# Hybrid attention layer with cross attention and a routed mixture of experts

A Trainium2 kernel in raw Bass, and a series of changes to it. Each change is traced through the code, then its result is given.

Five engine programs run side by side in one block and are ordered only by semaphores. In the attention part every use of a PSUM bank is a numbered entry of `JOB`: PE fills bank n % 8 and increments `filled`, and ACT or DVE empties it and increments `evacuated`, for which PE waits before the bank's next fill. Sync streams weight groups and later expert chunks through the 12 slots of `ring`. The expert part runs `pair(p)` on PE, ACT and DVE, two expert steps per trip: gather rows, gate and up matmuls into `gate_ps` and `up_ps`, activation into `hbuf`, transposes through `tr_ps`, the down matmul, and a `scatter` that adds `ysb` through `SgT` into four accumulator banks. Counting semaphores such as `gu_read`, `h_ready`, `sgT_sb` and `y_sb` order the steps.

## The inputs

The reference program's inputs, by name, type and shape:

~~~text
x: float32 [1, 256, 1024]
mem: float32 [1, 256, 1024]
w_in: float32 [1, 1024, 3080]
b_forget: float32 [1, 8]
w_mix_out: float32 [1, 1024, 1024]
rel_bias: float32 [32, 8]
ln1_g: float32 [1, 1024]
ln1_b: float32 [1, 1024]
w_cq: float32 [1, 1024, 1024]
w_ck: float32 [1, 1024, 1024]
w_cv: float32 [1, 1024, 1024]
w_co: float32 [1, 1024, 1024]
ln2_g: float32 [1, 1024]
ln2_b: float32 [1, 1024]
w_router: float32 [1, 1024, 32]
b_router: float32 [1, 32]
w_gate_up: float32 [1, 32, 1024, 2048]
b_gate_up: float32 [1, 32, 2048]
w_down: float32 [1, 32, 1024, 1024]
b_down: float32 [1, 32, 1024]
ln3_g: float32 [1, 1024]
ln3_b: float32 [1, 1024]
~~~

## The kernel

This version passes the check below. Parts that the changes do not touch are left out, as marked.

~~~python
import math
from contextlib import ExitStack
import numpy as np
import concourse.bass as bass
from concourse import mybir
P = 128
D = 1024
T = 256
TT = T // P
KD = D // P
HD = 64
NFOX = 8
NMOBA = 8
NH = NFOX + NMOBA
FW = NFOX * HD
NMEM = 256
NCH = 4
CHD = D // NCH
NE = 32
F = D
TOPK = 4
LIMIT = 7.0
SW_ALPHA = 1.702
ALPHA = 2.0 ** 0.25
EPS = 1e-5
NEG = -1e30
HALF = 512
CAP = 64
NBUCKETS, MAXDIST = 32, 128
XB = T // CAP - 1
NQ = NE * XB
MAXX = (T * TOPK) // CAP
NSTEP = NE + MAXX + 2
C_ID = 0
C_AID = C_ID + P
C_TRI = C_AID + P
C_ONE = C_TRI + P
C_STR = C_ONE + P
C_SEL = C_STR + P
C_MASK = C_SEL + P
# ... lines 41 to 43 left out
C_EID = C_IO32 + NE
C_BLK = C_EID + 1
C_EPS = C_BLK + 1
NCONST = C_EPS + 1
GROUPS = ["qf", "kf", "vf", "qm", "km", "vm", "ck0", "ck1", "cv0", "cv1",
          "wo0", "wo1", "cq0", "cq1", "co0", "co1"]
GSLOTS = 6
CH = 12
GUC = 8
def t5_bucket(n):
    exact = NBUCKETS // 2
    if n < exact:
        return n
    big = exact + int(np.float32(math.log(n / exact)) / np.float32(math.log(MAXDIST / exact)) * (NBUCKETS - exact))
    return min(big, NBUCKETS - 1)
# ... lines 59 to 82 left out
def prefix_jobs():
# ... lines 84 to 87 left out
    for g in ("km", "vm", "ck0", "ck1", "cv0", "cv1"):
        order += [(g, 0), (g, 1)]
    for s in range(NH + 3):
        if s < NH:
            order += ([("nc", s)] if s < NFOX else []) + [("qk", s)]
        if 0 <= s - 2 < NH:
            order += [("pt", s - 2)]
        if 0 <= s - 3 < NH and (s - 3) % 2 == 0:
            order += [("o", (s - 3) // 2)]
    order += [("wo0", 0), ("wo1", 0), ("wo0", 1), ("wo1", 1)]
# ... lines 98 to 111 left out
def hybrid_layer(nc, x, mem, w_in, b_forget, w_mix_out, rel_bias, ln1_g, ln1_b, w_cq, w_ck, w_cv, w_co,
# ... lines 113 to 115 left out
    ALU = mybir.AluOpType
    ACT = mybir.ActivationFunctionType
    AX = mybir.AxisListType.X
    JOB = prefix_jobs()
    NJOB = len(JOB)
    ctx = ExitStack()
    with ctx:
        ctx.enter_context(nc.allow_non_contiguous_dma("rows of weights, skewed and broadcast rows"))
        def sb(name, shape, dt=f32):
            return ctx.enter_context(nc.sbuf_tensor(name, shape, dt))
        def sem(name):
            return ctx.enter_context(nc.semaphore(name))
        ring = sb("ring", [P, CH, 2048])
        K = sb("K", [P, NCONST])
# ... lines 130 to 132 left out
        reg_c = sb("reg_c", [P, KD, T])
        reg_q = sb("reg_q", [P, 4096])
        reg_k = sb("reg_k", [P, 2048])
        reg_v = sb("reg_v", [P, TT, D])
        kcT = sb("kcT", [P, KD, NMEM])
        vc = sb("vc", [P, 2, D])
        L = sb("L", [P, 4, 512])
        PT = sb("PT", [P, 2, 512])
# ... lines 141 to 143 left out
        bf = sb("bf", [NFOX, 1])
        rel1 = sb("rel1", [NBUCKETS + 1, NMOBA])
        c8 = sb("c8", [P, 3 * P])
        ccol = sb("ccol", [P, TT, NFOX])
        negmax = sb("negmax", [P, NH + NCH, TT])
        psums = sb("psums", [P, NH + NCH, TT])
        rsums = sb("rsums", [P, NH + NCH, TT])
        stats = sb("stats", [P, 3, TT, 2, 6])
        mv = sb("mv", [P, 3, TT, 2])
# ... lines 153 to 160 left out
        M = sb("M", [P, TT, NE])
        E = sb("E", [P, TT, NE])
        gsum = sb("gsum", [P, TT, 2])
        RK = sb("RK", [P, TT, NSTEP])
        GT = sb("GT", [P, TT, NSTEP])
        SEL = sb("SEL", [P, NSTEP])
        cand = sb("cand", [NQ, 4])
        Pq = sb("Pq", [NQ, MAXX])
        ctl = sb("ctl", [1, MAXX + 1], i32)
        lng = reg_q[:, 2048:3072]
        lnb = reg_q[:, 3072:4096]
        t5row = L[0:NMOBA, 0, 0:3 * P]
        after = L[:, :, :].rearrange("p a b -> p (a b)")
        rep = after[:, 0:384].rearrange("p (j t q) -> p j t q", j=2, t=TT)
        repT = after[0:NQ, 384:896].rearrange("p (j t) -> p j t", j=2)
        S = after[:, 896:1152].rearrange("p (t c) -> p t c", t=TT)
        Sg = after[:, 1152:1408].rearrange("p (t c) -> p t c", t=TT)
        SgT = after[:, 1408:1664]
        bsel = after[:, 1664:1792].rearrange("p (i c) -> p i c", i=2)
        fz = PT[0:NFOX, :, :].rearrange("p a b -> p (a b)").rearrange("p (i t) -> p i t", i=4)
# ... lines 181 to 183 left out
        x2 = mem_nat
        qpad = reg_q[:, :].rearrange("p (i e t) -> p i e t", i=NH // 2, e=2)
        kT = reg_k[:, :].rearrange("p (i t) -> p i t", i=NH // 2)
        qcT = reg_q[:, 0:2048].rearrange("p (i t) -> p i t", i=KD)
        xgT = reg_q[:, 0:1024].rearrange("p (k c) -> p k c", k=KD)
        hT = reg_q[:, 1024:1536]
        bgu = kcT[:, :, :].rearrange("p k m -> p (k m)")
        bdn = vc[:, 0, :]
        ysb = vc[:, 1, :]
        Xg = reg_k[:, 0:1024]
        gbuf = reg_k[:, 1024:1536]
# ... lines 195 to 200 left out
        bank = [ctx.enter_context(nc.psum_tensor(f"bank{b}", [P, HALF], f32)) for b in range(8)]
        gate_ps, up_ps, xy_ps, tr_ps = bank[0], bank[1], bank[2], bank[3]
        acc = [[bank[4], bank[5]], [bank[6], bank[7]]]
        t5_dram = nc.dram_tensor("t5_rows", (NMOBA, 3 * P), f32).ap()
        filled = [sem(f"filled{b}") for b in range(8)]
        evacuated = [sem(f"evacuated{b}") for b in range(8)]
        const_in = sem("const_in")
        x_in = sem("x_in")
        mem_in = sem("mem_in")
        wf_in = sem("wf_in")
        rel_in = sem("rel_in")
        rel_one = sem("rel_one")
        lncol_in = sem("lncol_in")
        ln_in = [sem(f"ln{i}_in") for i in range(3)]
        router_in = sem("router_in")
        bgu_in = sem("bgu_in")
        bdn_in = sem("bdn_in")
        t5_stored = sem("t5_stored")
        t5_in = sem("t5_in")
        group_in = [sem(f"group_in{s}") for s in range(GSLOTS)]
        zeroed = sem("zeroed")
        q_zeroed = sem("q_zeroed")
        dve_step = sem("dve_step")
        act_step = sem("act_step")
        fz_ready = sem("fz_ready")
        fl_ready = sem("fl_ready")
        logits_max = sem("logits_max")
        exp_done = sem("exp_done")
        rsum_ready = sem("rsum_ready")
        probs_ready = sem("probs_ready")
        pv_done = sem("pv_done")
        c8_ready = sem("c8_ready")
        var_ready = sem("var_ready")
        std_ready = sem("std_ready")
        xhat_ready = sem("xhat_ready")
        gained = sem("gained")
        ln_out = sem("ln_out")
        ntop_ready = sem("ntop_ready")
        gexp_ready = sem("gexp_ready")
# ... lines 240 to 243 left out
        tables_ready = sem("tables_ready")
        moe_zeroed = sem("moe_zeroed")
        chunk_in = [sem(f"chunk_in{c}") for c in range(CH)]
        chunks_used = sem("chunks_used")
# ... lines 248 to 253 left out
        xgTa_sb, xgTb_sb = sem("xgTa_sb"), sem("xgTb_sb")
        gu_done, gu_read = sem("gu_done"), sem("gu_read")
        g_ready, sig_ready, gs_ready, h_ready = sem("g_ready"), sem("sig_ready"), sem("gs_ready"), sem("h_ready")
        hT_done, hT_sb = sem("hT_done"), sem("hT_sb")
        y_done, y_sb = sem("y_done"), sem("y_sb")
        sgT_done, sgT_sb = sem("sgT_done"), sem("sgT_sb")
        scattered = sem("scattered")
        stored = sem("stored")
        def wait_bank(eng, name):
            n = JOB[name]
            if n >= 8:
                eng.wait_ge(evacuated[n % 8], n // 8)
        def wait_filled(eng, name):
            n = JOB[name]
            eng.wait_ge(filled[n % 8], n // 8 + 1)
        def wait_evacuated(eng, name):
            n = JOB[name]
            eng.wait_ge(evacuated[n % 8], n // 8 + 1)
        def B(name):
            return bank[JOB[name] % 8]
        def fill(ins, name):
            ins.then_inc(filled[JOB[name] % 8], 1)
        def evac(ins, name):
            ins.then_inc(evacuated[JOB[name] % 8], 1)
        def group_tile(g):
            s = GROUPS.index(g) % GSLOTS
            return ring[:, 2 * s:2 * s + 2, :].rearrange("p a (b n) -> p (a b) n", n=HALF)
        def wait_group(eng, g):
            n = GROUPS.index(g)
            eng.wait_ge(group_in[n % GSLOTS], 16 * (n // GSLOTS + 1))
        FOX_BASE = {"qf": 0, "kf": FW, "vf": 2 * FW}
        MOBA_BASE = 3 * FW + NFOX
        MOBA = {"qm": MOBA_BASE, "km": MOBA_BASE + FW, "vm": MOBA_BASE + 2 * FW}
        def group_source(g):
            if g in FOX_BASE or g in MOBA:
                c = FOX_BASE[g] if g in FOX_BASE else MOBA[g]
                w = w_in[0][:, c:c + FW]
            else:
                w = {"ck": w_ck, "cv": w_cv, "wo": w_mix_out, "cq": w_cq, "co": w_co}[g[:2]][0]
                w = w[:, int(g[2]) * HALF:(int(g[2]) + 1) * HALF]
            return w.rearrange("(k p) n -> p k n", p=P)
        def chunk_source(e, c):
            if c < GUC:
                w = w_gate_up[0][bass.ds(e, 1), c * P:(c + 1) * P, :]
                return w.rearrange("o p n -> (o p) n")
            w = w_down[0][bass.ds(e, 1), (c - GUC) * 2 * P:(c - GUC + 1) * 2 * P, :]
            return w.rearrange("o (j p) n -> p (o j) n", p=P)
        def chunk_tile(c):
            return ring[:, c, :] if c < GUC else ring[:, c, :].rearrange("p (j n) -> p j n", j=2)
        block = ctx.enter_context(nc.Block())
        @block.sync
        def _(sp):
            for n, g in enumerate(GROUPS):
                if n >= GSLOTS:
                    wait_filled(sp, (GROUPS[n - GSLOTS], 1))
                sp.dma_start(group_tile(g), group_source(g)).then_inc(group_in[n % GSLOTS], 16)
            def load_chunk(e, c):
                sp.dma_start(chunk_tile(c), chunk_source(e, c)).then_inc(chunk_in[c], 16)
            for n in range(len(GROUPS) - GSLOTS, len(GROUPS)):
                wait_filled(sp, (GROUPS[n], 1))
                for c in (2 * (n % GSLOTS), 2 * (n % GSLOTS) + 1):
                    load_chunk(0, c)
            def wait_used(c, n):
                if c == GUC - 1:
                    sp.wait_ge(gu_done, n)
                elif c == CH - 1:
                    sp.wait_ge(y_done, n)
                else:
                    counted = c + 1 if c < GUC else c
                    sp.wait_ge(chunks_used, n * (CH - 2) + (counted - (CH - 2)))
            with sp.Fori(1, NE) as n:
                for c in range(CH):
                    wait_used(c, n)
                    load_chunk(n, c)
            sp.wait_ge(tables_ready, 1)
            pairs = sp.value_load(ctl[0:1, MAXX:MAXX + 1], min_val=0, max_val=MAXX // 2)
            with sp.If(pairs > 0):
                with sp.Fori(0, pairs * 2) as m:
                    e = sp.value_load(ctl[0:1, bass.ds(m, 1)], min_val=0, max_val=NE - 1)
                    for c in range(CH):
                        wait_used(c, m + NE)
                        load_chunk(e, c)
            for tt in range(TT):
                sp.wait_ge(ln_out, 2 * TT + tt + 1)
                sp.dma_start(out[0, tt * P:(tt + 1) * P, :], x_nat[:, tt, :]).then_inc(stored, 16)
            sp.wait_ge(stored, 16 * TT)
        @block.gpsimd
        def _(pool):
            nc.gpsimd.memset(c8[:, :], 0.0)
            nc.gpsimd.memset(RK[:, :, :], 0.0)
            nc.gpsimd.memset(GT[:, :, :], 0.0)
            nc.gpsimd.memset(SEL[:, :], 0.0).then_inc(zeroed, 1)
            def normalise(h, wid):
                pool.wait_ge(rsum_ready, h + 1)
                for tt, (a, b) in enumerate(wid):
                    last = nc.gpsimd.tensor_scalar(L[:, h % 4, a:b], L[:, h % 4, a:b],
                                                   rsums[:, h, tt:tt + 1], None, ALU.mult)
                last.then_inc(probs_ready, 1)
            def ln_bias(i, dst):
                pool.wait_ge(ln_in[i], 32)
                for tt in range(TT):
                    pool.wait_ge(gained, TT * i + tt + 1)
                    nc.gpsimd.tensor_tensor(dst[:, tt, :], dst[:, tt, :], lnb[:, :], ALU.add).then_inc(ln_out, 1)
            for h in range(NH):
                normalise(h, [(0, P), (P, 3 * P)])
            ln_bias(0, x1)
            for h in range(NH, NH + NCH):
                normalise(h, [(0, 256), (256, 512)])
            wait_filled(pool, ("co", NCH - 1))
            nc.gpsimd.memset(bgu, 0.0)
            nc.gpsimd.memset(SgT, 0.0)
            nc.gpsimd.memset(vc[:, :, :], 0.0).then_inc(moe_zeroed, 1)
            ln_bias(1, x2)
        @block.scalar
        def _(act):
            steps = [0]
            def chain(ins):
                steps[0] += 1
                ins.then_inc(act_step, 1)
                act.wait_ge(act_step, steps[0])
            act.dma_start(x_nat[:, :, :], x[0].rearrange("(t p) d -> p t d", p=P)).then_inc(x_in, 16)
            act.dma_start(K[:, :], consts).then_inc(const_in, 16)
            act.dma_start(mem_nat, mem[0].rearrange("(t p) d -> p t d", p=P)).then_inc(mem_in, 16)
            act.dma_start(wf[:, :, :], w_in[0][:, 3 * FW:3 * FW + NFOX].rearrange("(k p) n -> p k n", p=P)).then_inc(wf_in, 16)
            act.dma_start(bf[:, :], b_forget[0].rearrange("(h o) -> h o", o=1)).then_inc(wf_in, 16)
            act.wait_ge(rel_one, 1)
            act.dma_start(rel1[0:NBUCKETS, :], rel_bias).then_inc(rel_in, 16)
            for i, v in enumerate((ln1_g, ln1_b, ln2_g, ln2_b)):
                act.dma_start(lncol[:, i, :], v[0].rearrange("(k p) -> p k", p=P)).then_inc(lncol_in, 16)
            act.dma_start(wr[:, :, :], w_router[0].rearrange("(k p) n -> p k n", p=P)).then_inc(router_in, 16)
            act.dma_start(brow[:, :], b_router.to_broadcast([P, NE])).then_inc(router_in, 16)
            def load_ln(i, g, b):
                act.dma_start(lng[:, :], g.to_broadcast([P, D])).then_inc(ln_in[i], 16)
                act.dma_start(lnb[:, :], b.to_broadcast([P, D])).then_inc(ln_in[i], 16)
            def copy(name, dst, src=None, scale=1.0):
                wait_filled(act, name)
                evac(nc.scalar.activation(dst, B(name)[:, :] if src is None else src, ACT.Copy, scale=scale), name)
            def copy_q(name, i, scale):
                wait_filled(act, name)
                v = B(name)[:, :].rearrange("p (i t) -> p i t", i=2)
                nc.scalar.activation(qpad[0:64, i:i + 2, 0, :], v[0:64], ACT.Copy, scale=scale)
                evac(nc.scalar.activation(qpad[64:128, i:i + 2, 1, :], v[64:128], ACT.Copy, scale=scale), name)
            for j in (0, 2):
                copy(("xT", j), reg_b[:, 2 * j:2 * j + 2, :], B(("xT", j))[:, :].rearrange("p (a t) -> p a t", a=2))
# ... lines 398 to 415 left out
            for g in range(2):
                for i in range(2):
                    copy((f"cv{g}", i), vc[:, i, g * HALF:(g + 1) * HALF])
            def exps(h, wid, src=None):
                act.wait_ge(logits_max, h + 1)
                for tt, (a, b) in enumerate(wid):
                    s = L[:, h % 4, a:b] if src is None else src[:, a:b]
                    last = nc.scalar.activation(L[:, h % 4, a:b], s, ACT.Exp, bias=negmax[:, h, tt:tt + 1],
                                                accum_out=psums[:, h, tt:tt + 1])
                return last
            for s in range(NH + 3):
                if s < NH:
                    exps(s, [(0, P), (P, 3 * P)]).then_inc(exp_done, 1)
                if 0 <= s - 2 < NH:
                    h = s - 2
                    if h >= 2:
# ... lines 432 to 435 left out
                    copy(("pt", h), PT[:, h % 2, 0:3 * P], B(("pt", h))[:, 0:3 * P])
                if 0 <= s - 3 < NH and (s - 3) % 2 == 1:
                    i = (s - 3) // 2
                    copy(("o", i), reg_c[:, i, :], B(("o", i))[:, 0:T])
            wait_filled(act, ("qk", NH - 1))
            load_ln(0, ln1_g, ln1_b)
            def std(i, tt):
                act.wait_ge(var_ready, TT * i + tt + 1)
                nc.scalar.activation(rstd[:, i, tt, 0:1], mv[:, i, tt, 1:2], ACT.Sqrt,
                                     bias=K[:, C_EPS:C_EPS + 1]).then_inc(std_ready, 1)
            def xT_copies(tag, i):
                for k in range(0, KD, 2):
                    name = (tag, k)
                    wait_filled(act, name)
                    evac(nc.scalar.activation(reg_b[:, k, :], B(name)[:, 0:T], ACT.Identity,
                                              scale=lncol[:, i, k:k + 1], bias=lncol[:, i + 1, k:k + 1]), name)
# ... lines 452 to 459 left out
            for s in range(NCH + 2):
                if s < NCH:
                    h = NH + s
                    last = exps(h, [(0, 256), (256, 512)], B(("cqk", s)))
                    evac(last, ("cqk", s))
# ... lines 465 to 469 left out
                if 0 <= s - 2 < NCH:
                    h = s - 2
                    copy(("co", h), reg_c[:, 2 * h:2 * h + 2, :], B(("co", h))[:, :].rearrange("p (a t) -> p a t", a=2))
            act.wait_ge(moe_zeroed, 1)
            act.dma_start(bgu[0:NE, :], b_gate_up[0]).then_inc(bgu_in, 16)
            act.dma_start(bdn[0:NE, :], b_down[0]).then_inc(bdn_in, 16)
            for tt in range(TT):
                std(1, tt)
# ... lines 478 to 484 left out
            def evac_xg(half, m):
                act.wait_ge((xg0_done, xg1_done)[half], m)
                nc.scalar.activation(Xg[:, half * HALF:(half + 1) * HALF], (xy_ps, tr_ps)[half][:, :],
                                     ACT.Copy).then_inc((xg0_sb, xg1_sb)[half], 1)
            def evac_xgT(half, m):
                act.wait_ge((xgTa_done, xgTb_done)[half], m)
                nc.scalar.activation(xgT[:, 4 * half:4 * half + 4, :],
                                     (xy_ps, tr_ps)[half][:, :].rearrange("p (k c) -> p k c", k=4),
                                     ACT.Copy).then_inc((xgTa_sb, xgTb_sb)[half], 1)
# ... lines 494 to 497 left out
            def pair(p):
                for i in range(2):
                    act.wait_ge(g_ready, p * 2 + (i + 1))
                    nc.scalar.activation(sig, gbuf, ACT.Sigmoid, scale=SW_ALPHA).then_inc(sig_ready, 1)
                    if i == 0:
                        act.wait_ge(sgT_done, p + 1)
                        act.wait_ge(scattered, p + 1)
                        nc.scalar.activation(SgT[:, :], tr_ps[:, 0:T], ACT.Copy).then_inc(sgT_sb, 1)
                    else:
                        evac_xg(0, p + 2)
                        evac_xg(1, p + 2)
                    act.wait_ge(hT_done, p * 2 + (i + 1))
                    nc.scalar.activation(hT, tr_ps[:, :], ACT.Copy).then_inc(hT_sb, 1)
                    if i == 1:
                        evac_xgT(0, p + 2)
                        evac_xgT(1, p + 2)
            with act.Fori(0, NE // 2) as p:
                pair(p)
            act.wait_ge(tables_ready, 1)
            extra = act.value_load(ctl[0:1, MAXX:MAXX + 1], min_val=0, max_val=MAXX // 2)
            with act.If(extra > 0):
                with act.Fori(NE // 2, extra + NE // 2) as p:
                    pair(p)
            for tt in range(TT):
                std(2, tt)
        @block.vector
        def _(dve):
            steps = [0]
            def chain(ins):
                steps[0] += 1
                ins.then_inc(dve_step, 1)
                dve.wait_ge(dve_step, steps[0])
            def copy(name, dst, src=None):
                wait_filled(dve, name)
                evac(nc.vector.tensor_copy(dst, B(name)[:, :] if src is None else src), name)
            def two(name):
                return B(name)[:, :].rearrange("p (a t) -> p a t", a=2)
            nc.vector.memset(rel1[:, :], 1.0).then_inc(rel_one, 1)
            nc.vector.memset(qpad[64:128, :, 0, :], 0.0)
            nc.vector.memset(qpad[0:64, :, 1, :], 0.0).then_inc(q_zeroed, 1)
            for j in (1, 3):
                copy(("xT", j), reg_b[:, 2 * j:2 * j + 2, :], two(("xT", j)))
            for j in (1, 3):
                copy(("mT", j), reg_c[:, 2 * j:2 * j + 2, :], two(("mT", j)))
            wait_filled(dve, ("f", 0))
            dve.wait_ge(wf_in, 32)
            evac(nc.vector.tensor_scalar(fz[:, 0, :], B(("f", 0))[0:NFOX, 0:T], bf[:, 0:1], None, ALU.add), ("f", 0))
            wait_evacuated(dve, ("f", 0))
            nc.vector.scalar_tensor_tensor(out=fz[:, 1, :], in0=fz[:, 0, :], scalar=-1.0, in1=fz[:, 0, :],
                                           op0=ALU.mult, op1=ALU.max).then_inc(fz_ready, 1)
            dve.wait_ge(fl_ready, 1)
            chain(nc.vector.scalar_tensor_tensor(out=fz[:, 2, :], in0=fz[:, 0, :], scalar=0.0, in1=fz[:, 3, :],
                                                 op0=ALU.min, op1=ALU.subtract))
            dve.wait_ge(const_in, 16)
            dve.wait_ge(zeroed, 1)
            chain(nc.vector.tensor_tensor_scan(c8[0:NFOX, P:3 * P], K[0:NFOX, C_ONE:C_ONE + 1].to_broadcast([NFOX, T]),
                                               fz[:, 2, :], 0.0, ALU.mult, ALU.add))
# ... lines 555 to 567 left out
            def inverse_sums(h):
                dve.wait_ge(exp_done, h + 1)
                nc.vector.reciprocal(rsums[:, h, :], psums[:, h, :]).then_inc(rsum_ready, 1)
            wait_evacuated(dve, ("cT", 0))
            dve.wait_ge(t5_in, 16)
            for h in range(NH + 1):
                if h < NH:
                    if h < NFOX:
                        name = ("nc", h)
# ... lines 577 to 617 left out
            def xT_copies(tag, i):
                dve.wait_ge(lncol_in, 64)
                for k in range(1, KD, 2):
                    name = (tag, k)
                    wait_filled(dve, name)
                    evac(nc.vector.tensor_scalar(reg_b[:, k, :], B(name)[:, 0:T], lncol[:, i, k:k + 1],
                                                 lncol[:, i + 1, k:k + 1], ALU.mult, ALU.add), name)
            def gain(i, dst, tag):
                dve.wait_ge(ln_in[i], 32)
                for tt in range(TT):
                    nc.vector.tensor_tensor(dst[:, tt, :], dst[:, tt, :], lng[:, :], ALU.mult).then_inc(gained, 1)
            wait_filled(dve, ("o", NH // 2 - 1))
            residual(0, x_nat, x1, ("wo0", "wo1"))
            xT_copies("x1T", 0)
# ... lines 632 to 637 left out
            for h in range(NCH + 1):
                if h < NCH:
                    name = ("cqk", h)
                    wait_filled(dve, name)
                    if h >= 0:
                        prev = ("pt", NH - 4 + h)
                        wait_filled(dve, prev)
                    nc.vector.tensor_reduce(out=negmax[:, NH + h, :], in_=two(name), op=ALU.max, axis=AX,
                                            negate=True).then_inc(logits_max, 1)
                if h >= 1:
                    dve.wait_ge(evacuated[JOB[("cqk", h - 1)] % 8], JOB[("cqk", h - 1)] // 8 + 1)
                    nc.vector.reciprocal(rsums[:, NH + h - 1, :], psums[:, NH + h - 1, :]).then_inc(rsum_ready, 1)
            dve.wait_ge(ln_out, TT)
            residual(1, x1, x2, ("co0", "co1"))
# ... lines 652 to 724 left out
            def places(dst, p, gates):
                for i in range(2):
                    for tt in range(TT):
                        rk = RK[:, tt, bass.ds(p * 2 + i, 1)]
                        if gates:
                            last = nc.vector.tensor_scalar(dst[:, tt, i * CAP:(i + 1) * CAP], io64, rk,
                                                           GT[:, tt, bass.ds(p * 2 + i, 1)], ALU.is_equal, ALU.mult)
                        else:
                            last = nc.vector.tensor_scalar(dst[:, tt, i * CAP:(i + 1) * CAP], io64, rk, None, ALU.is_equal)
                return last
            def select(i, step):
                nc.vector.tensor_copy(bsel[:, i, :], SEL[:, bass.ds(step, 1)].to_broadcast([P, CAP])).then_inc(bsel_ready, 1)
            places(S, 0, False).then_inc(s_ready, 1)
            for i in range(2):
                select(i, i)
            places(Sg, 0, True).then_inc(sg_ready, 1)
            def pair(p):
                for i in range(2):
                    n1 = p * 2 + (i + 1)
                    dve.wait_ge(gu_done, n1)
                    nc.vector.tensor_scalar(gbuf, gate_ps[:, :], LIMIT, None, ALU.min).then_inc(g_ready, 1)
                    nc.vector.tensor_scalar(ubuf, up_ps[:, :], LIMIT, -LIMIT, ALU.min, ALU.max).then_inc(gu_read, 1)
                    select(i, p * 2 + (i + 2))
                    dve.wait_ge(sig_ready, n1)
                    dve.wait_ge(g_ready, n1)
                    nc.vector.tensor_tensor(gs, gbuf, sig, ALU.mult).then_inc(gs_ready, 1)
                    dve.wait_ge(gs_ready, n1)
                    dve.wait_ge(gu_read, n1)
                    nc.vector.scalar_tensor_tensor(out=hbuf, in0=ubuf, scalar=1.0, in1=gs,
                                                   op0=ALU.add, op1=ALU.mult).then_inc(h_ready, 1)
                    if i == 0:
                        places(S, p + 1, False).then_inc(s_ready, 1)
                    else:
                        places(Sg, p + 1, True).then_inc(sg_ready, 1)
                    dve.wait_ge(y_done, n1)
                    rows = slice(i * CAP, (i + 1) * CAP)
                    nc.vector.tensor_copy(ysb[rows, 0:HALF], xy_ps[0:CAP, :])
                    nc.vector.tensor_copy(ysb[rows, HALF:D], xy_ps[CAP:P, :]).then_inc(y_sb, 1)
            with dve.Fori(0, NE // 2) as p:
                pair(p)
            extra = dve.value_load(ctl[0:1, MAXX:MAXX + 1], min_val=0, max_val=MAXX // 2)
            with dve.If(extra > 0):
                with dve.Fori(NE // 2, extra + NE // 2) as p:
                    pair(p)
            dve.wait_ge(scattered, extra + (NE // 2 + 1))
            for tt in range(TT):
                for half in range(2):
# ... lines 772 to 785 left out
        def _(pe):
# ... lines 787 to 800 left out
            wait_bank(pe, ("t5", 0))
            fill(mm(B(("t5", 0))[0:NMOBA, 0:3 * P], rel1[:, :], K[0:NBUCKETS + 1, C_T5:C_T5 + 3 * P],
                    start=True, stop=True), ("t5", 0))
            pe.wait_ge(wf_in, 32)
# ... lines 805 to 811 left out
            def columns_out(g, src):
                w = group_tile(g)
                wait_group(pe, g)
                for j in range(2):
                    name = (g, j)
                    wait_bank(pe, name)
                    for a in range(2):
                        c = (2 * j + a) * P
                        for k in range(KD):
                            last = mm(B(name)[:, a * T:(a + 1) * T], w[:, k, c:c + P], src[:, k, :],
                                      start=(k == 0), stop=(k == KD - 1))
                    fill(last, name)
            def tokens_out(g, src, tt):
                w = group_tile(g)
                wait_group(pe, g)
                name = (g, tt)
                wait_bank(pe, name)
                for k in range(KD):
                    last = mm(B(name)[:, :], src[:, k, tt * P:(tt + 1) * P], w[:, k, :],
                              start=(k == 0), stop=(k == KD - 1))
                fill(last, name)
# ... lines 833 to 837 left out
            name = ("cT", 0)
            pe.wait_ge(c8_ready, 1)
            wait_bank(pe, name)
            for tt in range(TT):
                last = nc.tensor.transpose(B(name)[:, tt * P:(tt + 1) * P], c8[:, P + tt * P:P + (tt + 1) * P], ident)
            fill(last, name)
            columns_out("km", reg_b)
            for tt in range(TT):
                tokens_out("vm", reg_b, tt)
            for j in range(4):
                wait_evacuated(pe, ("mT", j))
            columns_out("ck0", reg_c)
            columns_out("ck1", reg_c)
            for tt in range(TT):
                tokens_out("cv0", reg_c, tt)
            for tt in range(TT):
                tokens_out("cv1", reg_c, tt)
            pe.wait_ge(q_zeroed, 1)
            for g in ("qf", "kf", "qm", "km", "vf", "vm"):
                for j in range(2):
                    wait_evacuated(pe, (g, j))
            for s in range(NH + 3):
                if s < NH:
                    h = s
                    if h < NFOX:
                        name = ("nc", h)
                        wait_bank(pe, name)
                        fill(mm(B(name)[:, 0:3 * P], ident[:, h:h + 1].to_broadcast([P, P]), c8[:, :],
                                start=True, stop=True), name)
                    name = ("qk", h)
                    wait_bank(pe, name)
                    i, e = h // 2, h % 2
                    mm(B(name)[:, 0:P], qpad[:, i, e, 0:P], kT[:, i, 0:P], start=True, stop=True)
                    fill(mm(B(name)[:, P:3 * P], qpad[:, i, e, P:T], kT[:, i, :], start=True, stop=True), name)
                if 0 <= s - 2 < NH:
                    h = s - 2
                    name = ("pt", h)
# ... lines 875 to 878 left out
                    fill(last, name)
                if 0 <= s - 3 < NH:
                    h = s - 3
                    i, e = h // 2, h % 2
# ... lines 883 to 892 left out
                    else:
                        last.then_inc(pv_done, 1)
            for i in range(NH // 2):
                wait_evacuated(pe, ("o", i))
            for tt in range(TT):
                for g in ("wo0", "wo1"):
                    tokens_out(g, reg_c, tt)
            def transposes(tag, src, i):
                for tt in range(TT):
                    pe.wait_ge(xhat_ready, TT * i + tt + 1)
                for k in range(KD):
                    name = (tag, k)
                    wait_bank(pe, name)
                    for tt in range(TT):
                        last = nc.tensor.transpose(B(name)[:, tt * P:(tt + 1) * P], src[:, tt, k * P:(k + 1) * P], ident)
                    fill(last, name)
                for k in range(KD):
                    wait_evacuated(pe, (tag, k))
# ... lines 911 to 916 left out
            for s in range(NCH + 2):
# ... lines 918 to 925 left out
                if 0 <= s - 1 < NCH:
                    h = s - 1
                    name = ("cpt", h)
                    wait_bank(pe, name)
                    pe.wait_ge(probs_ready, NH + h + 1)
                    for m in range(2):
                        for tt in range(TT):
# ... lines 933 to 935 left out
                if 0 <= s - 2 < NCH:
# ... lines 937 to 940 left out
                    for a in range(2):
                        for m in range(2):
                            last = mm(B(name)[:, a * T:(a + 1) * T], vc[:, m, h * CHD + a * P:h * CHD + (a + 1) * P],
                                      PT[:, h % 2, m * T:(m + 1) * T], start=(m == 0), stop=(m == 1))
                    fill(last, name)
# ... lines 946 to 980 left out
            wait_evacuated(pe, ("tabT", 1))
            ov = B(name)
            for j in range(2):
                for tt in range(TT):
                    c = (2 * j + tt) * MAXX
                    mm(ov[:, c:c + MAXX], repT[:, j, tt * P:(tt + 1) * P], Pq[:, :], start=True, stop=True)
            mm(ov[:, 4 * MAXX:5 * MAXX], K[0:NQ, C_SEL:C_SEL + P], Pq[:, :], start=True, stop=True)
            mm(ov[0:1, 5 * MAXX:6 * MAXX], K[0:NQ, C_EID:C_EID + 1], Pq[:, :], start=True, stop=True)
            fill(mm(ov[0:1, 6 * MAXX:6 * MAXX + 1], K[0:NQ, C_ONE:C_ONE + 1], cand[:, 1:2], start=True, stop=True), name)
            pe.wait_ge(moe_zeroed, 1)
            pe.wait_ge(bgu_in, 16)
            for b in range(8):
                last_job = max(n for n in JOB.values() if n % 8 == b)
                if last_job == JOB[("over", 0)]:
                    pe.wait_ge(tables_ready, 1)
                else:
                    pe.wait_ge(evacuated[b], last_job // 8 + 1)
            def gather(m):
                pe.wait_ge(s_ready, m)
                for half in range(2):
                    dst = (xy_ps, tr_ps)[half]
                    for tt in range(TT):
                        last = mm(dst[:, :], S[:, tt, :], x2[:, tt, half * HALF:(half + 1) * HALF],
                                  start=(tt == 0), stop=(tt == TT - 1))
                    last.then_inc((xg0_done, xg1_done)[half], 1)
            def transpose_xg(half, m):
                pe.wait_ge((xg0_sb, xg1_sb)[half], m)
                for j in range(4):
                    k = 4 * half + j
                    last = nc.tensor.transpose((xy_ps, tr_ps)[half][:, j * P:(j + 1) * P], Xg[:, k * P:(k + 1) * P], ident)
                last.then_inc((xgTa_done, xgTb_done)[half], 1)
            pe.wait_ge(ln_out, 2 * TT)
            gather(1)
            for tt in range(TT):
                for half in range(2):
                    mm(acc[tt][half][:, :], K[:, C_AID:C_AID + P], x2[:, tt, half * HALF:(half + 1) * HALF],
                       start=True, stop=False, skip_group_check=True)
            for half in range(2):
                transpose_xg(half, 1)
            pe.wait_ge(bdn_in, 16)
            for tt in range(TT):
                for half in range(2):
                    mm(acc[tt][half][:, :], repT[:, 1, tt * P:(tt + 1) * P], bdn[0:NQ, half * HALF:(half + 1) * HALF],
                       start=False, stop=False, skip_group_check=True)
            def scatter():
                for tt in range(TT):
                    for half in range(2):
                        last = mm(acc[tt][half][:, :], SgT[:, tt * P:(tt + 1) * P], ysb[:, half * HALF:(half + 1) * HALF],
                                  start=False, stop=False, skip_group_check=True)
                last.then_inc(scattered, 1)
            def gate_up(p, i):
                n = p * 2 + i
                pe.wait_ge(gu_read, n)
                pe.wait_ge(bsel_ready, n + 1)
                for ps, c0 in ((gate_ps, 0), (up_ps, F)):
                    for half in range(2):
                        c = c0 + half * HALF
                        mm(ps[half * CAP:(half + 1) * CAP, :], bsel[:, i, :], bgu[:, c:c + HALF], start=True, stop=False)
                if i == 0:
                    pe.wait_ge(xgTa_sb, p + 1)
                for k in range(KD):
                    if i == 0 and k == KD // 2:
                        pe.wait_ge(xgTb_sb, p + 1)
                    pe.wait_ge(chunk_in[k], n * 16 + 16)
                    for ps, c0 in ((gate_ps, 0), (up_ps, F)):
                        for half in range(2):
                            c = c0 + half * HALF
                            last = mm(ps[half * CAP:(half + 1) * CAP, :], xgT[:, k, i * CAP:(i + 1) * CAP],
                                      ring[:, k, c:c + HALF], start=False, stop=(k == KD - 1))
                    if k < KD - 1:
                        last.then_inc(chunks_used, 1)
                last.then_inc(gu_done, 1)
            def transpose_h(n1):
                pe.wait_ge(h_ready, n1)
                for j in range(4):
                    last = nc.tensor.transpose(tr_ps[:, j * P:(j + 1) * P], hbuf[:, j * P:(j + 1) * P], ident)
                last.then_inc(hT_done, 1)
            def down(p, n, ks):
                for k in ks:
                    c, j = GUC + k // 2, k % 2
                    if j == 0:
                        pe.wait_ge(chunk_in[c], n * 16 + 16)
                    w = chunk_tile(c)
                    a = (k % 4) * P + (k // 4) * CAP
                    for half in range(2):
                        last = mm(xy_ps[half * CAP:(half + 1) * CAP, :], hT[:, a:a + CAP],
                                  w[:, j, half * HALF:(half + 1) * HALF], start=(k == 0), stop=(k == KD - 1))
                    if j and k < KD - 1:
                        last.then_inc(chunks_used, 1)
                if k == KD - 1:
                    last.then_inc(y_done, 1)
            def pair(p):
                gate_up(p, 0)
                pe.wait_ge(y_sb, p * 2)
                pe.wait_ge(sgT_sb, p)
                scatter()
                pe.wait_ge(sg_ready, p + 1)
                pe.wait_ge(xgTb_sb, p + 1)
                for tt in range(TT):
                    last = nc.tensor.transpose(tr_ps[:, tt * P:(tt + 1) * P], Sg[:, tt, :], ident)
                last.then_inc(sgT_done, 1)
                pe.wait_ge(sgT_sb, p + 1)
                transpose_h(p * 2 + 1)
                pe.wait_ge(hT_sb, p * 2 + 1)
                down(p, p * 2, range(KD))
                gate_up(p, 1)
                pe.wait_ge(y_sb, p * 2 + 1)
                gather(p + 2)
                pe.wait_ge(xg1_sb, p + 2)
                transpose_h(p * 2 + 2)
                transpose_xg(0, p + 2)
                pe.wait_ge(hT_sb, p * 2 + 2)
                pe.wait_ge(xgTa_sb, p + 2)
                down(p, p * 2 + 1, range(KD // 2))
                transpose_xg(1, p + 2)
                down(p, p * 2 + 1, range(KD // 2, KD))
            with pe.Fori(0, NE // 2) as p:
                pair(p)
            pe.wait_ge(tables_ready, 1)
            extra = pe.value_load(ctl[0:1, MAXX:MAXX + 1], min_val=0, max_val=MAXX // 2)
            with pe.If(extra > 0):
                with pe.Fori(NE // 2, extra + NE // 2) as p:
                    pair(p)
            pe.wait_ge(y_sb, extra * 2 + NE)
            pe.wait_ge(sgT_sb, extra + NE // 2)
            scatter()
INS = ["x", "mem", "w_in", "b_forget", "w_mix_out", "rel_bias", "ln1_g", "ln1_b", "w_cq", "w_ck", "w_cv", "w_co",
       "ln2_g", "ln2_b", "w_router", "b_router", "w_gate_up", "b_gate_up", "w_down", "b_down", "ln3_g", "ln3_b"]
def kernel(**inputs):
    import concourse.bacc as bacc
    from concourse.bass_utils import run_bass_kernel_spmd
    nc = bacc.Bacc("TRN2", target_bir_lowering=False, num_devices=1)
    arrays = {f"in_{n}": np.ascontiguousarray(inputs[n]) for n in INS}
    arrays["in_consts"] = constants()
    args = [nc.dram_tensor(n, a.shape, mybir.dt.from_np(a.dtype), kind="ExternalInput").ap() for n, a in arrays.items()]
    out = nc.dram_tensor("out", (1, T, D), mybir.dt.float32, kind="ExternalOutput").ap()
    hybrid_layer(nc, *args, out)
    r = run_bass_kernel_spmd(nc, [arrays], core_ids=[0])
    return r.results[0]["out"]
~~~

## The check

Each version is built for the chip and then run in the instruction-level simulator with its race detector on. The run must end, and the outputs must be finite and agree with the reference within bounds. A version can fail by a data race (a PSUM bank conflict among them), a semaphore race, a deadlock, NaN or inf, wrong values, a read of memory that it has not written, or a refusal by the build. The simulator fills memory that was never written with NaN and refuses most reads of bytes that still belong to an earlier tile.

## Change 1, to the kernel above

~~~diff
--- before.py
+++ after.py
@@ -852,7 +852,6 @@
                 tokens_out("cv0", reg_c, tt)
             for tt in range(TT):
                 tokens_out("cv1", reg_c, tt)
-            pe.wait_ge(q_zeroed, 1)
             for g in ("qf", "kf", "qm", "km", "vf", "vm"):
                 for j in range(2):
                     wait_evacuated(pe, (g, j))
~~~

The change removes PE's wait on `q_zeroed` that stood before the loop of ("qk", h) matmuls; DVE still zeroes the halves of `qpad` and increments the semaphore. Two things are to be checked: whether both DVE memsets of `qpad` are ordered before PE's first ("qk", 0) matmul by a wait that remains, and whether ACT's `copy_q` writes touch only bytes outside those memsets.

DVE issues the two `qpad` memsets and after them the copies of ("xT", 1), ("xT", 3), ("mT", 1) and ("mT", 3). PE runs `wait_evacuated(pe, ("mT", j))` for j from 0 to 3 before `columns_out("ck0", reg_c)`, which stands ahead of every ("qk", h) matmul. The count n // 8 + 1 on a bank needs job n's own evacuation, because `wait_bank` holds back the bank's next fill. For j = 3 that is DVE's fourth copy after the memsets. DVE's queue is strict FIFO, and both memsets stand ahead of that copy, so its increment, for which PE waits, covers them. The zeros are in SBUF before PE reads `qpad`.

`copy_q` writes `qpad[0:64, i:i + 2, 0, :]` and `qpad[64:128, i:i + 2, 1, :]`. The memsets cover `qpad[64:128, :, 0, :]` and `qpad[0:64, :, 1, :]`. In each half of the third index ACT and DVE hold opposite 64 partitions, so they share no byte. PE's waits for ("qf", j) and ("qm", j) still stand before the first matmul.

Verdict: it passes the check.

Result: the version passed the check.

## Change 2, to the kernel above

~~~diff
--- before.py
+++ after.py
@@ -361,8 +361,9 @@
                 normalise(h, [(0, 256), (256, 512)])
             wait_filled(pool, ("co", NCH - 1))
             nc.gpsimd.memset(bgu, 0.0)
-            nc.gpsimd.memset(SgT, 0.0)
-            nc.gpsimd.memset(vc[:, :, :], 0.0).then_inc(moe_zeroed, 1)
+            nc.gpsimd.memset(bdn, 0.0).then_inc(moe_zeroed, 1)
+            nc.gpsimd.memset(SgT, 0.0).then_inc(sgT_sb, 1)
+            nc.gpsimd.memset(ysb, 0.0).then_inc(y_sb, 1)
             ln_bias(1, x2)
         @block.scalar
         def _(act):
@@ -749,7 +750,7 @@
                     dve.wait_ge(g_ready, n1)
                     nc.vector.tensor_tensor(gs, gbuf, sig, ALU.mult).then_inc(gs_ready, 1)
                     dve.wait_ge(gs_ready, n1)
-                    dve.wait_ge(gu_read, n1)
+                    dve.wait_ge(gu_read, p * 2 + (i + 2))
                     nc.vector.scalar_tensor_tensor(out=hbuf, in0=ubuf, scalar=1.0, in1=gs,
                                                    op0=ALU.add, op1=ALU.mult).then_inc(h_ready, 1)
                     if i == 0:
@@ -995,6 +996,7 @@
                     pe.wait_ge(tables_ready, 1)
                 else:
                     pe.wait_ge(evacuated[b], last_job // 8 + 1)
+            pe.sem_inc(gu_read, 1)
             def gather(m):
                 pe.wait_ge(s_ready, m)
                 for half in range(2):
@@ -1030,7 +1032,7 @@
                 last.then_inc(scattered, 1)
             def gate_up(p, i):
                 n = p * 2 + i
-                pe.wait_ge(gu_read, n)
+                pe.wait_ge(gu_read, n + 1)
                 pe.wait_ge(bsel_ready, n + 1)
                 for ps, c0 in ((gate_ps, 0), (up_ps, F)):
                     for half in range(2):
@@ -1071,8 +1073,8 @@
                     last.then_inc(y_done, 1)
             def pair(p):
                 gate_up(p, 0)
-                pe.wait_ge(y_sb, p * 2)
-                pe.wait_ge(sgT_sb, p)
+                pe.wait_ge(y_sb, p * 2 + 1)
+                pe.wait_ge(sgT_sb, p + 1)
                 scatter()
                 pe.wait_ge(sg_ready, p + 1)
                 pe.wait_ge(xgTb_sb, p + 1)
@@ -1084,7 +1086,7 @@
                 pe.wait_ge(hT_sb, p * 2 + 1)
                 down(p, p * 2, range(KD))
                 gate_up(p, 1)
-                pe.wait_ge(y_sb, p * 2 + 1)
+                pe.wait_ge(y_sb, p * 2 + 2)
                 gather(p + 2)
                 pe.wait_ge(xg1_sb, p + 2)
                 transpose_h(p * 2 + 2)
@@ -1101,8 +1103,8 @@
             with pe.If(extra > 0):
                 with pe.Fori(NE // 2, extra + NE // 2) as p:
                     pair(p)
-            pe.wait_ge(y_sb, extra * 2 + NE)
-            pe.wait_ge(sgT_sb, extra + NE // 2)
+            pe.wait_ge(y_sb, extra * 2 + (NE + 1))
+            pe.wait_ge(sgT_sb, extra + (NE // 2 + 1))
             scatter()
 INS = ["x", "mem", "w_in", "b_forget", "w_mix_out", "rel_bias", "ln1_g", "ln1_b", "w_cq", "w_ck", "w_cv", "w_co",
        "ln2_g", "ln2_b", "w_router", "b_router", "w_gate_up", "b_gate_up", "w_down", "b_down", "ln3_g", "ln3_b"]
~~~

The change gives `sgT_sb`, `y_sb` and `gu_read` one early increment each, splits the memset of `vc`, and raises several waits on these semaphores by one. Two things are to be checked: whether `gate_up` overwrites `gate_ps` and `up_ps` only after DVE's reads of the previous step, and whether `transpose_h(p * 2 + 1)` writes `tr_ps` only after ACT's copy into `SgT` has read it.

`pe.sem_inc(gu_read, 1)` adds one before the loop, and DVE adds one per step on its `ubuf` instruction. Step n in `gate_up` waits for n + 1, so n of those come from DVE, for steps 0 to n - 1, and each step's read of `gate_ps` is queued ahead of its read of `up_ps`. The two banks are overwritten only after their reads.

`sgT_sb` gets one increment from Pool's memset of `SgT` and one per pair from ACT's copy, so it stands at p + 1 before pair p's copy. The wait after the `Sg` transposes is still `pe.wait_ge(sgT_sb, p + 1)`; in pair 0 Pool's increment alone meets it. `transpose_h(p * 2 + 1)` then waits only for `h_ready`, which DVE signals after `sig_ready`, and ACT gives `sig_ready` before it waits for `sgT_done`. PE can therefore write all 512 columns of `tr_ps` while ACT has yet to read columns 0 to 255. Nothing orders the two on this bank, which the Trainium skill's page "PSUM — Partial Sum Buffer" calls a collision, and `SgT` may receive values of `hbuf`.

Verdict: it fails with a data race.

Result: the version failed with a data race.

~~~text
PsumBankConflict: PSUM bank conflict (core 0): Activation READ(bank3) and the earlier PE WRITE(bank3) both use PSUM bank 3, partitions 0-31, and nothing orders them: the earlier instruction is PE instruction #724 and engine Activation is only synchronized with PE instructions through #720. Two engines may not access one 2048-byte PSUM bank within the same 32-partition quadrant at the same time, reads included and whether or not their bytes overlap (here partitions 0-127 on PE and 0-127 on Activation): the bank is one single-ported RAM per partition and the hardware does not arbitrate. On trn2 the NEFF runs to completion and NRT reports TRAINIUM_NC_ERROR_TYPE_PSUM_COLLISION (NRT_EXEC_COMPLETED_WITH_ERR, code 1004), a colliding read can return corrupted data and a colliding Activation or DVE write is mostly dropped; measured for every pairing of a PE write, an Activation read or write and a DVE read or write in one block, clean across quadrants and across banks. Order the two with a semaphore wait, or put them on different banks. (neuron-cc's scheduler fences such pairs, in a pass concourse does not run; Tile serializes the accesses to each PSUM bank.)
[cut]
~~~

## Change 3, to the kernel above

~~~diff
--- before.py
+++ after.py
@@ -361,8 +361,9 @@
                 normalise(h, [(0, 256), (256, 512)])
             wait_filled(pool, ("co", NCH - 1))
             nc.gpsimd.memset(bgu, 0.0)
-            nc.gpsimd.memset(SgT, 0.0)
-            nc.gpsimd.memset(vc[:, :, :], 0.0).then_inc(moe_zeroed, 1)
+            nc.gpsimd.memset(bdn, 0.0).then_inc(moe_zeroed, 1)
+            nc.gpsimd.memset(SgT, 0.0).then_inc(sgT_sb, 1)
+            nc.gpsimd.memset(ysb, 0.0).then_inc(y_sb, 1)
             ln_bias(1, x2)
         @block.scalar
         def _(act):
@@ -749,7 +750,7 @@
                     dve.wait_ge(g_ready, n1)
                     nc.vector.tensor_tensor(gs, gbuf, sig, ALU.mult).then_inc(gs_ready, 1)
                     dve.wait_ge(gs_ready, n1)
-                    dve.wait_ge(gu_read, n1)
+                    dve.wait_ge(gu_read, p * 2 + (i + 2))
                     nc.vector.scalar_tensor_tensor(out=hbuf, in0=ubuf, scalar=1.0, in1=gs,
                                                    op0=ALU.add, op1=ALU.mult).then_inc(h_ready, 1)
                     if i == 0:
@@ -995,6 +996,7 @@
                     pe.wait_ge(tables_ready, 1)
                 else:
                     pe.wait_ge(evacuated[b], last_job // 8 + 1)
+            pe.sem_inc(gu_read, 1)
             def gather(m):
                 pe.wait_ge(s_ready, m)
                 for half in range(2):
@@ -1071,20 +1073,20 @@
                     last.then_inc(y_done, 1)
             def pair(p):
                 gate_up(p, 0)
-                pe.wait_ge(y_sb, p * 2)
-                pe.wait_ge(sgT_sb, p)
+                pe.wait_ge(y_sb, p * 2 + 1)
+                pe.wait_ge(sgT_sb, p + 1)
                 scatter()
                 pe.wait_ge(sg_ready, p + 1)
                 pe.wait_ge(xgTb_sb, p + 1)
                 for tt in range(TT):
                     last = nc.tensor.transpose(tr_ps[:, tt * P:(tt + 1) * P], Sg[:, tt, :], ident)
                 last.then_inc(sgT_done, 1)
-                pe.wait_ge(sgT_sb, p + 1)
+                pe.wait_ge(sgT_sb, p + 2)
                 transpose_h(p * 2 + 1)
                 pe.wait_ge(hT_sb, p * 2 + 1)
                 down(p, p * 2, range(KD))
                 gate_up(p, 1)
-                pe.wait_ge(y_sb, p * 2 + 1)
+                pe.wait_ge(y_sb, p * 2 + 2)
                 gather(p + 2)
                 pe.wait_ge(xg1_sb, p + 2)
                 transpose_h(p * 2 + 2)
@@ -1101,8 +1103,8 @@
             with pe.If(extra > 0):
                 with pe.Fori(NE // 2, extra + NE // 2) as p:
                     pair(p)
-            pe.wait_ge(y_sb, extra * 2 + NE)
-            pe.wait_ge(sgT_sb, extra + NE // 2)
+            pe.wait_ge(y_sb, extra * 2 + (NE + 1))
+            pe.wait_ge(sgT_sb, extra + (NE // 2 + 1))
             scatter()
 INS = ["x", "mem", "w_in", "b_forget", "w_mix_out", "rel_bias", "ln1_g", "ln1_b", "w_cq", "w_ck", "w_cv", "w_co",
        "ln2_g", "ln2_b", "w_router", "b_router", "w_gate_up", "b_gate_up", "w_down", "b_down", "ln3_g", "ln3_b"]
~~~

The change adds one early increment to `sgT_sb`, `y_sb` and `gu_read`, splits the memset of `vc`, and raises waits by one, while `gate_up` keeps `gu_read` at `n`. Two things are to be checked: whether every `transpose_h(p * 2 + 1)` follows ACT's read of `tr_ps` into `SgT`, and whether `gate_up` writes `gate_ps` and `up_ps` only after DVE has read the previous step.

`sgT_sb` receives one increment from Pool's memset of `SgT` and one per pair from ACT's copy of `tr_ps[:, 0:T]`. PE's wait before `transpose_h(p * 2 + 1)` is for p + 2, which is Pool's one and p + 1 copies. The copy of pair p + 1 waits for `sgT_done` at p + 2, which PE has not issued yet, so the last of these copies is pair p's own. ACT has read `tr_ps` before PE writes it.

In `gate_up`, step n waits for `gu_read` at n, and PE's early increment supplies one, so this line asks for only n - 1 steps of DVE. The order comes from `h_ready`. In step n - 1 DVE waits for `g_ready` at n and `gu_read` at n + 1 before the `hbuf` instruction: its reads of `gate_ps` and `up_ps` are complete by then. PE waits for `h_ready` at n in `transpose_h(p * 2 + 1)`, which stands before `gate_up(p, 1)`, and in `transpose_h(p * 2 + 2)`, which stands before the next pair's `gate_up(p, 0)`. Both banks are free at every step.

Verdict: it passes the check.

Result: the version passed the check.

## Change 4, on top of change 3

~~~diff
--- before.py
+++ after.py
@@ -1032,7 +1032,7 @@
                 last.then_inc(scattered, 1)
             def gate_up(p, i):
                 n = p * 2 + i
-                pe.wait_ge(gu_read, n)
+                pe.wait_ge(gu_read, n + 1)
                 pe.wait_ge(bsel_ready, n + 1)
                 for ps, c0 in ((gate_ps, 0), (up_ps, F)):
                     for half in range(2):
~~~

The change raises the `gu_read` wait in `gate_up` from `n` to `n + 1`, in a version where PE increments `gu_read` once before the loop. Two things are to be checked: whether the early `pe.sem_inc` and DVE's increments always bring `gu_read` to `n + 1` without a deadlock, and whether that count implies that DVE has finished reading `gate_ps` and `up_ps` of step `n - 1`.

PE runs `pe.sem_inc(gu_read, 1)` in its own program before the loop, so `gate_up(0, 0)` finds the count of 1 that it needs. For step n of 1 or more the wait is for n + 1, which is PE's one and n from DVE. Before that `gate_up` PE has passed `transpose_h(n)`, which waits for `h_ready` at n. DVE gives that count in step n - 1, after its own wait for `gu_read` at p * 2 + (i + 2), which is n + 1 for that step. The nth DVE increment sits on the `ubuf` instruction, queued earlier in the same step and waiting in that step only for `gu_done` at n, which PE has signalled. The count is thus already there, and no circle forms.

The nth DVE increment is attached to `nc.vector.tensor_scalar(ubuf, up_ps[:, :], ...)` of step n - 1, so it fires when that read of `up_ps` completes. The read of `gate_ps` stands one instruction earlier on DVE's FIFO queue, and DVE waits for its `g_ready` before it produces `hbuf`. At n + 1 both banks of step n - 1 have been read.

Verdict: it passes the check.

Result: the version passed the check.

## Change 5, on top of change 4

~~~diff
--- before.py
+++ after.py
@@ -750,7 +750,7 @@
                     dve.wait_ge(g_ready, n1)
                     nc.vector.tensor_tensor(gs, gbuf, sig, ALU.mult).then_inc(gs_ready, 1)
                     dve.wait_ge(gs_ready, n1)
-                    dve.wait_ge(gu_read, p * 2 + (i + 2))
+                    dve.wait_ge(gu_read, n1)
                     nc.vector.scalar_tensor_tensor(out=hbuf, in0=ubuf, scalar=1.0, in1=gs,
                                                    op0=ALU.add, op1=ALU.mult).then_inc(h_ready, 1)
                     if i == 0:
~~~

The change lowers DVE's wait on `gu_read` before the write of `hbuf` from `p * 2 + (i + 2)` to `n1`, with PE's early increment kept. Two things are to be checked: whether the write of `ubuf` is complete before `scalar_tensor_tensor` reads it, and whether `gate_up` still overwrites `gate_ps` and `up_ps` only after DVE's reads of the step before.

In the step with count n1 DVE issues, in this order, `gbuf`, `ubuf`, the copy in `select` and the `gs` product. The lowered wait, `dve.wait_ge(gu_read, n1)`, is met by PE's one increment and n1 - 1 of DVE's, so it no longer covers this step's `ubuf`. The line before it does: `dve.wait_ge(gs_ready, n1)` needs the completion of this step's `gs` instruction, which is queued two places behind `ubuf`. The Trainium skill's page "VectorE: DVE Perf Modes" names a semaphore or one intervening Vector op as enough to remove a stale read on the same engine; here stand two ops and a wait. `scalar_tensor_tensor` reads the finished `ubuf`.

`gate_up` waits for `gu_read` at n + 1, and that line is not touched. PE's own increment is one of these, so n come from DVE, each attached to the read of `up_ps` in steps 0 to n - 1, with the read of `gate_ps` ahead of it in the queue. DVE's lowered wait adds and removes no increment, so PE overwrites both banks only after step n - 1 has been read.

Verdict: it passes the check.

Result: the version passed the check.

## Change 6, on top of change 4

~~~diff
--- before.py
+++ after.py
@@ -750,7 +750,7 @@
                     dve.wait_ge(g_ready, n1)
                     nc.vector.tensor_tensor(gs, gbuf, sig, ALU.mult).then_inc(gs_ready, 1)
                     dve.wait_ge(gs_ready, n1)
-                    dve.wait_ge(gu_read, p * 2 + (i + 2))
+                    dve.wait_ge(gu_read, n1)
                     nc.vector.scalar_tensor_tensor(out=hbuf, in0=ubuf, scalar=1.0, in1=gs,
                                                    op0=ALU.add, op1=ALU.mult).then_inc(h_ready, 1)
                     if i == 0:
@@ -1073,8 +1073,8 @@
                     last.then_inc(y_done, 1)
             def pair(p):
                 gate_up(p, 0)
-                pe.wait_ge(y_sb, p * 2 + 1)
-                pe.wait_ge(sgT_sb, p + 1)
+                pe.wait_ge(y_sb, p * 2)
+                pe.wait_ge(sgT_sb, p)
                 scatter()
                 pe.wait_ge(sg_ready, p + 1)
                 pe.wait_ge(xgTb_sb, p + 1)
~~~

The change lowers by one DVE's `gu_read` wait before `hbuf` and PE's `y_sb` and `sgT_sb` waits before the `scatter` in `pair`, with the early increments kept. Two things are to be checked: whether DVE's copies into `ysb` and ACT's copy into `SgT` for the preceding pair are complete before `scatter` reads them, and whether `ubuf` is written before `scalar_tensor_tensor` reads it.

Pool's early increment stays in `sgT_sb` and `y_sb`. For `SgT` the lowered wait is covered elsewhere: pair p - 1 ran `pe.wait_ge(sgT_sb, p + 2)` with its own p before `transpose_h`, so its copy is complete. In pair 0 Pool's memsets precede the `ln_out` increments that PE awaits in `pe.wait_ge(ln_out, 2 * TT)`.

For `ysb` take p = 1. The wait is `pe.wait_ge(y_sb, p * 2)`, for 2, and Pool's one with DVE's one from step 0 meet it. Step 1 writes `ysb[rows, 0:HALF]` and `ysb[rows, HALF:D]` for rows 64 to 127, after `y_done` at 2, and its increment would be the third. `gate_up(1, 0)` waits for `gu_read` at 3, which DVE gives before those copies. `scatter` therefore reads all 128 rows of `ysb` with nothing that orders it after step 1's copies: a data race, and stale rows can enter the accumulators.

`ubuf` is safe: `dve.wait_ge(gs_ready, n1)` awaits an instruction queued behind its write.

Verdict: it fails with a data race.

Result: the version failed with a data race.

~~~text
RaceCondition: Single-core race (core 0)
READ(vc) without proper synchronization with prior op WRITE(vc) which is DVE instruction #234, but this READ is only synchronized with DVE instructions through #229.
Prior Instruction I-1243 : DVE TensorCopy wait:S[y_done]>=R[DVE_tmp_1169] out=[dt.float32@vc_set+132096:[[2048, 64], [1, 512]]] in=[dt.float32@bank2_set:[[512, 64], [1, 512]]] 
Current Instruction I-2402 :  PE Matmult wait:S[sgT_sb]>=R[PE_PE___fori_2337_i_snap_2340] out=[dt.float32@bank4_set:[[512, 128], [1, 512]]] in=[dt.float32@vc_set+1024:[[2048, 128], [1, 512]], dt.float32@L_set+1408:[[2048, 128], [1, 128]]] start_tensor_calc=False stop_tensor_calc=False tile_size=(128, 128) tile_position=(0, 0) 
~~~
